# A change to a kernel

A Trainium2 kernel in Tile for eight cores. Each change is traced through the code before it is run; then its result is given, and at the end why.

## The inputs

From the reference program:

~~~python
D_MODEL = 2048
BATCH = 1
SEQ = 512
DEPTH = 1
MIX_WIDTH = D_MODEL
HG_DK = 128
HG_DV = 128
HG_HEADS = (MIX_WIDTH // 2) // HG_DV
HG_K = HG_HEADS * HG_DK
HG_V = HG_HEADS * HG_DV
GDN_DK = 128
GDN_DV = 128
GDN_HEADS = (MIX_WIDTH - HG_V) // GDN_DV
GDN_K = GDN_HEADS * GDN_DK
GDN_V = GDN_HEADS * GDN_DV
CONV_W = 4
CHUNK = 64
D_FF = 4 * D_MODEL
N_DIR = 2
EPS = 1e-6
IN_SPLITS = (HG_K, HG_K, HG_K, HG_V, HG_V,
             GDN_K, GDN_K, GDN_V, GDN_V,
             N_DIR * GDN_HEADS, N_DIR * GDN_HEADS)
IN_COLS = sum(IN_SPLITS)
kernel_name = "hymba_style_hgrn2_gated_deltanet_encoder_layer"
_first_inputs = setup_float32
_narrow_inputs = setup_float32
~~~

The reference program's inputs, by name, type and shape, before any split over the cores:

~~~text
x: bfloat16 [1, 512, 2048]
norm1_w: bfloat16 [1, 2048]
w_in: bfloat16 [1, 2048, 9248]
hg_lb_logits_fwd: bfloat16 [2, 1024]
hg_lb_logits_bwd: bfloat16 [2, 1024]
hg_norm_w: bfloat16 [1, 128]
gdn_conv_w: bfloat16 [1, 4, 3072]
gdn_a_log: bfloat16 [1, 2, 8]
gdn_dt_bias: bfloat16 [1, 2, 8]
gdn_norm_w: bfloat16 [1, 128]
w_out: bfloat16 [1, 2048, 2048]
norm2_w: bfloat16 [1, 2048]
w_mlp_in: bfloat16 [1, 2048, 8192]
w_mlp_out: bfloat16 [1, 8192, 2048]
final_norm_w: bfloat16 [2048]
~~~

## The kernel

This version passes the check below. Parts that the changes do not touch are left out, as marked.

~~~python
from contextlib import ExitStack
import numpy as np
import ml_dtypes
import concourse.bass as bass
import concourse.tile as tile
from concourse import mybir
ALL8 = ("core_a", "core_b", "hbm")
GROUPS = [list(range(8))]
BF = mybir.dt.bfloat16
F32 = mybir.dt.float32
U8 = mybir.dt.uint8
ACT = mybir.ActivationFunctionType
ALU = mybir.AluOpType
P, T, D, KT = 128, 512, 2048, 16
EPS = 1e-6
S_HQ, S_HFF, S_HFB, S_HI, S_HG, S_GQ, S_GK, S_GV, S_GZ = range(9)
def input_shard_spec():
    return {
        "hg_lb_logits_fwd": (None, ALL8),
        "hg_lb_logits_bwd": (None, ALL8),
        "gdn_a_log": (None, None, ALL8),
        "gdn_dt_bias": (None, None, ALL8),
# ... lines 23 to 28 left out
    }
def _const_bf():
    i = np.arange(P)
    ident = np.eye(P)
    s, t = i[:, None], i[None, :]
    neg_f = np.where(s <= t, 0.0, -1e9)
    neg_b = np.where(s >= t, 0.0, -1e9)
    tf, tb = s <= t, s >= t
    return np.concatenate([ident, neg_f, neg_b, tf, tb, ~tf, ~tb], 1).astype(ml_dtypes.bfloat16)
def _const_u8():
    r = np.arange(P)
    parts = []
# ... lines 41 to 52 left out
def kernel(tc, ins, outs):
    nc = tc.nc
    out = outs[0]
    V, S, G, PE = nc.vector, nc.scalar, nc.gpsimd, nc.tensor
# ... lines 57 to 61 left out
    with ExitStack() as top:
        wp = top.enter_context(tc.sbuf_pool(name="wp", bufs=1))
        cp = top.enter_context(tc.sbuf_pool(name="cp", bufs=1))
# ... lines 65 to 67 left out
        cq = ph1.enter_context(tc.sbuf_pool(name="cq", bufs=1))
        xst = ExitStack()
        xp = xst.enter_context(tc.sbuf_pool(name="xp", bufs=1))
        NB = {"s": 3, "h": 2, "a": 1}
        def psg(name, shape=(P, 512), dt=F32, tag="s"):
            return pp.tile(list(shape), dt, name=name, tag=tag, bufs=NB[tag])
        def psm(name, shape=(P, 512), dt=F32):
            return pp.tile(list(shape), dt, name=name, tag="mm", bufs=2)
        x = ins["x"]
        rows = cq.tile([64, P], BF, name="rows")
        cbf = cp.tile([P, cbf_np.shape[1]], BF, name="cbf")
        S.dma_start(out=cbf[:, 0:128], in_=cbf_d[:, 0:128])
        S.dma_start(out=rows[0:8, :], in_=ins["norm1_w"][0, :].rearrange("(a b) -> a b", b=P))
        S.preload_act_table_set("natural_log_exp_and_others")
        xq = xp.tile([P, 2, 1024], BF, name="xq")
# ... lines 83 to 85 left out
        ident = cbf[:, 0:128]
        neg = [cbf[:, 128:256], cbf[:, 256:384]]
        w_in = ins["w_in"]
        wst = {}
        EV = KT * 256 + 32
        pair = {}
        def load_stream(si):
            n_ = len(wst)
            if n_ % 2 == 0:
                pair[0] = winp.tile([P, EV], BF, name=f"wpair{n_ // 2}", tag=f"pair{n_ // 2}")
            t_ = pair[0][:, (n_ % 2) * 2048:(n_ % 2) * 2048 + 2048].rearrange("p (k c) -> p k c", c=P)
            nc.sync.dma_start(out=t_, in_=w_in[0, :, bass.ds(pid * P + si * 1024, P)].rearrange("(k p) c -> p k c", p=P))
            wst[si] = t_
        load_stream(S_GK)
        whi = winp.tile([P, KT, P], BF, name="whi", tag="whi")
        wba = winp.tile([P, KT, 32], BF, name="wba", tag="wba")
        scal = cq.tile([P, 4], BF, name="scal")
        nc.sync.dma_start(out=cbf[:, 128:], in_=cbf_d[:, 128:])
        rows2 = cq.tile([32, P], BF, name="rows2")
# ... lines 105 to 109 left out
        cu = cq.tile([P, cu_np.shape[1]], U8, name="cu")
        nc.sync.dma_start(out=cu[:], in_=cu_d[:, :])
        G.dma_start(out=rows2[12:14, :], in_=ins["norm2_w"][0, :].rearrange("(a b) -> a b", b=P))
        G.dma_start(out=rows2[14:15, :], in_=ins["hg_norm_w"][:, :])
        G.dma_start(out=rows2[15:16, :], in_=ins["gdn_norm_w"][:, :])
        G.dma_start(out=rows2[16:18, :], in_=ins["hg_lb_logits_fwd"][:, :])
        G.dma_start(out=rows2[18:20, :], in_=ins["hg_lb_logits_bwd"][:, :])
        tri = [cbf[:, 384:512], cbf[:, 512:640]]
        ntri = [cbf[:, 640:768], cbf[:, 768:896]]
        epsc = cp.tile([P, 2], F32, name="epsc")
        G.memset(epsc[:, 0:1], EPS)
        G.memset(epsc[:, 1:2], 128 * EPS)
        ones1 = cq.tile([P, P], BF, name="ones1")
        G.memset(ones1[:], 1.0)
        ones128 = cq.tile([P, P], BF, name="ones128")
        G.memset(ones128[:], 128.0)
        onesm = cp.tile([P, P], BF, name="onesm")
        G.memset(onesm[:], 1.0 / 128)
        zer = cq.tile([P, P], BF, name="zer")
        G.memset(zer[:], 0.0)
        rsF = cq.tile([P, T], BF, name="rsF")
        G.memset(rsF[:], 1.0)
        G.memset(rsF[:].rearrange("p (n c) -> p n c", c=128)[:, :, 0:1], 0.0)
        rsB = cq.tile([P, T], BF, name="rsB")
        G.memset(rsB[:], 1.0)
        G.memset(rsB[:].rearrange("p (n c) -> p n c", c=128)[:, :, 127:128], 0.0)
        rps = psg("rps", (P, 64), BF, "a")
        PE.transpose(rps[:, 0:8], rows[0:8, :], ident[0:8, 0:8])
        n1T = cq.tile([P, 8], F32, name="n1T")
        V.tensor_copy(n1T[:], rps[:, 0:8])
        def zero_bank(ap_):
            PE.matmul(ap_, zer[:], zer[:].unsqueeze(1).broadcast_to([P, 4, P]), start=True, stop=False, skip_group_check=True)
        hts = [winp.tile([P, 4, 2, 4, P], BF, name=f"ht{a}", tag=f"ht{a}") for a in range(2)]
        KA = [f * 8 + a * 4 + j for a in range(2) for j in range(4) for f in range(2)]
        KO = KA[::-1]
        def hk(kt):
            return hts[(kt % 8) // 4][:, :, kt // 8, kt % 4, :]
        ss1 = cp.tile([P, 4], F32, name="ss1")
        rstd1 = cp.tile([P, 1], F32, name="rstd1")
        junk = xp.tile([P, 1024], BF, name="junk")
        junk2 = xp.tile([P, 1024], BF, name="junk2")
        vhg = winp.tile([P, 4, P], BF, name="vhg")
        bg = winp.tile([P, 4, 4], F32, name="bg")
        hs = [xp.tile([P, 4, P], BF, name=f"hs{a}") for a in range(2)]
        bgp = psg("bgp", (P, 4, 32), tag="h")
        def bg_mm(a):
            for tt in range(4):
                for kt in KA[8 * a:8 * a + 8]:
                    PE.matmul(bgp[:, tt, :], hk(kt)[:, tt, :], wba[:, kt, :], start=a + tt == 0 and kt == KA[0], stop=kt == KA[-1], skip_group_check=True)
        ET_ = mybir.EngineType
        with tc.collective(replica_groups=GROUPS, shared_outs=[hts[0][:], hts[1][:]], sems=2) as cc, \
# ... lines 161 to 170 left out
            for a in range(2):
# ... lines 172 to 175 left out
                inc = cc.remote_dma_broadcast_einops(hts[a][:].rearrange("p t f j c -> p (t f) j c"), hs[a][:], remote_sem=cc.sems[a], repeat="R p j c -> S p R j c")
                cc.wait_inc(cc.sems[a], inc, acquire=[hts[a][:]])
            wps = psg("warm", tag="h")
            for i in range(10):
# ... lines 180 to 182 left out
            if True:
# ... lines 184 to 189 left out
                xown = cp.tile([P, 4, 256], BF, name="xown")
# ... lines 191 to 193 left out
                wo = wp.tile([P, KT, 256], BF, name="wo")
                nc.sync.dma_start(out=wo[:], in_=ins["w_out"][0].rearrange("(k p) c -> p k c", p=P))
                w1 = wp.tile([P, KT, 1024], BF, name="w1", tag="w1")
                for h in range(4):
                    nc.sync.dma_start(out=w1[:, 4 * h:4 * h + 4, :], in_=ins["w_mlp_in"][0, 512 * h:512 * h + 512, :].rearrange("(k p) c -> p k c", p=P))
                fnw = cp.tile([P, 256], BF, name="fnw")
                nc.sync.dma_start(out=fnw[:], in_=ins["final_norm_w"][0:256].partition_broadcast(P))
        xst.close()
        sp = ph1.enter_context(tc.sbuf_pool(name="sp", bufs=1, reuse_waits="tile"))
        rp2 = psg("rp2", (P, 64), BF, "a")
        PE.transpose(rp2[:, 0:20], rows2[0:20, :], ident[0:20, 0:20])
        cols = cp.tile([P, 20], F32, name="cols")
        V.tensor_copy(cols[:], rp2[:, 0:20])
        n2T = cols[:, 12:14]
        hgn, gdnn = cols[:, 14:15], cols[:, 15:16]
        CL = -40.0
        def tmp(name, tag, bufs):
            return sp.tile([P, T], F32, name=name, tag=tag, bufs=bufs)
        def proj(si, name, tag, bufs):
            ps = psm(name)
            for kt in KO:
                PE.matmul(ps[:], wst[si][:, kt, :], hk(kt), start=kt == KO[0], stop=kt == KO[-1])
            u = tmp(name + "_u", tag, bufs)
            with tc.high_priority(2000):
                V.tensor_scalar(u[:], ps[:], CL, None, op0=ALU.max)
            return u
        dg = cq.tile([P, 12, P], BF, name="dg")
        for i in (4, 5, 6, 7, 0, 1, 2, 3, 8, 9, 10, 11):
            V.tensor_scalar(dg[:, i, :], ident, cols[:, i:i + 1], None, op0=ALU.mult)
        def stream(si, name):
            ps = psm(name)
            ko = KA if si == S_GK else KO
            for kt in ko:
                PE.matmul(ps[:], wst[si][:, kt, :], hk(kt), start=kt == ko[0], stop=kt == ko[-1])
            u = sp.tile([P, T + 3], BF, name=name + "_pad", tag="upad", bufs=2)
            G.memset(u[:, 0:2], 0.0)
            G.memset(u[:, T + 2:T + 3], 0.0)
            with tc.high_priority(2000):
                S.copy(u[:, 2:T + 2], ps[:])
            return u
        def conv(u, name, cidx):
            pc = psg(name + "_c", tag="a")
            for j in range(4):
                PE.matmul(pc[:], dg[:, cidx * 4 + j, :], u[:, j:j + T], start=j == 0, stop=j == 3)
            return pc
        def conv_stream(si, name, cidx, outdt, pc=None):
# ... lines 240 to 243 left out
            o = uc if outdt == F32 else sp.tile([P, T], outdt, name=name + "_s")
# ... lines 245 to 251 left out
        def l2n(oe, name, ones, eps):
            o, rn = oe
            sq = sp.tile([P, T], BF, name=name + "_sq", tag="sq", bufs=2)
            S.activation(sq[:], o[:], ACT.Square)
            pn = psg(name + "_n", tag="a")
            PE.matmul(pn[:], ones[:], sq[:], start=True, stop=True)
            S.activation(rn[:], pn[:], ACT.Ln, bias=eps)
            S.activation(rn[:], rn[:], ACT.Exp, scale=-0.5)
            r = sp.tile([P, T], BF, name=name + "_nb")
            V.tensor_tensor(out=r[:], in0=o[:], in1=rn[:], op=ALU.mult)
            return r
        gk_u = sp.tile([P, T + 3], BF, name="gk_pad", tag="upad", bufs=2)
# ... lines 264 to 267 left out
        with tc.manual_schedule(engines={ET_.PE, ET_.Activation, ET_.DVE}):
# ... lines 269 to 281 left out
        kn_sq = sp.tile([P, T], BF, name="kn_sq", tag="sq", bufs=2)
        kn = sp.tile([P, T], BF, name="kn_nb")
# ... lines 284 to 297 left out
        beta = sp.tile([P, 4, 2], F32, name="beta")
# ... lines 299 to 302 left out
        nbeta = sp.tile([P, 4, 2], F32, name="nbeta")
        V.tensor_scalar(nbeta[:], beta[:], -1.0, None, op0=ALU.mult)
        za = sp.tile([P, 4, 2], F32, name="za")
        V.tensor_tensor(out=za[:], in0=bg[:, :, 2:4], in1=scal[:, 2:4].unsqueeze(1).broadcast_to([P, 4, 2]), op=ALU.add)
        ab = sp.tile([P, 4, 2], F32, name="ab")
        V.scalar_tensor_tensor(out=ab[:], in0=za[:], scalar=-1.0, in1=za[:], op0=ALU.mult, op1=ALU.max)
        S.activation(ab[:], ab[:], ACT.Exp, scale=-1.0)
        S.activation(ab[:], ab[:], ACT.Ln, bias=1.0)
        sfp = sp.tile([P, 4, 2], F32, name="sfp")
        V.scalar_tensor_tensor(out=sfp[:], in0=za[:], scalar=0.0, in1=ab[:], op0=ALU.max, op1=ALU.add)
        ea = sp.tile([P, 2], F32, name="ea")
        S.activation(ea[:], scal[:, 0:2], ACT.Exp)
        g = sp.tile([P, 2, 4], F32, name="g")
        V.scalar_tensor_tensor(out=g[:].rearrange("p d c -> p c d"), in0=sfp[:], scalar=-1.0,
                               in1=ea[:].unsqueeze(1).broadcast_to([P, 4, 2]), op0=ALU.mult, op1=ALU.mult)
        g3 = sp.tile([P, 3, 8], BF, name="g3")
        gr = sp.tile([P, 2, 8], F32, name="gr")
        gv = g[:].rearrange("p d c -> p (d c)")
        V.tensor_copy(g3[:, 0, :], gv)
        V.tensor_tensor(out=gr[:, 0, :], in0=gv, in1=g3[:, 0, :], op=ALU.subtract)
        V.tensor_copy(g3[:, 1, :], gr[:, 0, :])
        V.tensor_tensor(out=gr[:, 1, :], in0=gr[:, 0, :], in1=g3[:, 1, :], op=ALU.subtract)
        V.tensor_copy(g3[:, 2, :], gr[:, 1, :])
        pcg = psg("pcg", (P, 2, 3, 4))
        for d in range(2):
            for i_, lh in enumerate((tri[d], ntri[d], ones1[:])):
                for k_ in range(3):
                    PE.matmul(pcg[:, d, i_, :], lh, g3[:, k_, d * 4:d * 4 + 4], start=k_ == 0, stop=k_ == 2)
        ngc = sp.tile([P, 2, 4], F32, name="ngc")
        V.tensor_scalar(ngc[:], pcg[:, :, 0, :], -1.0, None, op0=ALU.mult)
        ec = sp.tile([P, 2, 3, 4], F32, name="ec")
        S.activation(ec[:], pcg[:], ACT.Exp)
        egB, ET = [], []
        for d in range(2):
            pb = psg(f"gcB{d}", (P, 4, P))
            for c in range(4):
                for k_ in range(3):
                    PE.matmul(pb[:, c, :], g3[:, k_, d * 4 + c:d * 4 + c + 1].broadcast_to([P, P]), tri[d], start=c + k_ == 0, stop=False, skip_group_check=True)
            e_ = sp.tile([P, T], BF, name=f"egB{d}")
            S.activation(e_[:], pb[:].rearrange("p c t -> p (c t)"), ACT.Exp)
            egB.append(e_)
            for c in range(4):
                PE.matmul(pb[:, c, :], ident, neg[d], start=False, stop=True, skip_group_check=True)
            et = sp.tile([P, 4, P], BF, name=f"ET{d}")
            for c in range(4):
                S.activation(et[:, c, :], pb[:, c, :], ACT.Exp, bias=ngc[:, d, c:c + 1])
            ET.append(et)
        xn2T = cp.tile([P, 2, 4, P], BF, name="xn2T")
        idf2 = cp.tile([P, P], F32, name="idf2")
        G.tensor_copy(idf2[:], ident)
        pG = psg("pG", (P, 4, P))
        for c in range(4):
            PE.matmul(pG[:, c, :], kn[:, c * P:(c + 1) * P], kn[:, c * P:(c + 1) * P], start=True, stop=True)
        nat = []
        for d in range(2):
            n_ = sp.tile([P, 4, P], BF, name=f"nat{d}")
# ... lines 359 to 364 left out
        kT = sp.tile([P, 4, P], BF, name="kT")
        S.copy(kT[:], pk[:])
        kd, kst = [], []
        for d in range(2):
            a_ = sp.tile([P, 4, P], BF, name=f"kd{d}")
            G.tensor_tensor(out=a_[:], in0=kT[:], in1=ec[:, d, 0, :].unsqueeze(2).broadcast_to([P, 4, P]), op=ALU.mult)
            b_ = sp.tile([P, 4, P], BF, name=f"kst{d}")
# ... lines 372 to 374 left out
        X, Z, Y = [], [], []
        with tc.issue_after(x_sent):
            for d in range(2):
                x_ = sp.tile([P, 4, P], BF, name=f"X{d}")
                z_ = sp.tile([P, 4, P], BF, name=f"Z{d}")
                y_ = sp.tile([P, 4, P], BF, name=f"Y{d}")
# ... lines 381 to 385 left out
                Y.append(y_)
        def colsel(t_, l, par):
            sz = 1 << l
            return t_[:].rearrange("p c (j b s) -> p (c j) b s", b=2, s=sz)[:, :, par, :]
        def lmask(l, kind):
            m = cu[:, (l * 2 + kind) * 64:(l * 2 + kind) * 64 + 64]
            return m
        def mview(ap_, l):
            return ap_.rearrange("p c (j s) -> p (c j) s", s=1 << l)
        cum = cq.tile([P, 14, 4, 64], U8, name="cum")
        with tc.issue_after(x_sent):
            G.tensor_copy(cum[:], cu[:, 0:896].rearrange("p (a b) -> p a b", b=64).unsqueeze(2).broadcast_to([P, 14, 4, 64]))
        def halfc(t_, l, par):
            return t_.rearrange("p (j b s) -> p j b s", b=2, s=1 << l)[:, :, par, :]
        for d in range(2):
# ... lines 401 to 430 left out
        dl = sp.tile([P, 2], F32, name="dl")
        V.tensor_tensor(out=dl[:], in0=cols[:, 16:20:2], in1=cols[:, 17:20:2], op=ALU.subtract)
        V.tensor_scalar(dl[:], dl[:], CL, None, op0=ALU.max)
        lbt = sp.tile([P, 2], F32, name="lbt")
        S.activation(lbt[:], dl[:], ACT.Exp, scale=-1.0)
        S.activation(lbt[:], lbt[:], ACT.Ln, bias=1.0)
        nlk = sp.tile([P, 2], F32, name="nlk")
        V.scalar_tensor_tensor(out=nlk[:], in0=dl[:], scalar=-1.0, in1=lbt[:], op0=ALU.mult, op1=ALU.subtract)
        S.activation(lbt[:], lbt[:], ACT.Exp, scale=-1.0)
        qx, kx, alph, Sref, aT = [], [], [], [], []
        scale_q = 128.0 ** -0.5
        hb_, hm_, hd_ = [], [], []
        for d, si in ((0, S_HFF), (1, S_HFB)):
# ... lines 444 to 463 left out
        vt = sp.tile([P, 4, P], BF, name="vt")
# ... lines 465 to 471 left out
        for d in range(2):
            qk_ = sp.tile([P, 4, P], BF, name=f"qkT{d}")
            V.tensor_tensor(out=qk_[:], in0=pQ[:], in1=ET[d][:], op=ALU.mult)
            qkT.append(qk_)
            qe_ = sp.tile([P, T], BF, name=f"qe{d}")
# ... lines 477 to 479 left out
        for d in range(2):
# ... lines 481 to 483 left out
            n_ = sp.tile([P, 4, P], BF, name=f"nw{d}")
# ... lines 485 to 490 left out
        vn = [sp.tile([P, 4, P], BF, name=f"vn{d}") for d in range(2)]
# ... lines 492 to 499 left out
        for step in range(4):
            for d in range(2):
# ... lines 502 to 505 left out
                nmm = 2 if step > 0 else 1
                def omm(lh, rh):
                    cnt_o[c] += 1
                    PE.matmul(po[:, c, :], lh, rh, start=step + d == 0, stop=cnt_o[c] == (4 if c in (1, 2) else 3), skip_group_check=True)
                if step > 0:
                    omm(Sb[d][:], qe[d][:, c * P:(c + 1) * P])
                if step < 3:
                    pkv = psg(f"pkv{step}{d}", (P, P), tag="a")
                    PE.matmul(pkv[:], kst[d][:, c, :], vn[d][:, c, :], start=True, stop=True)
                    sb_ = sp.tile([P, P], BF, name=f"S{step}{d}", tag=f"S{d}", bufs=2)
# ... lines 516 to 522 left out
        for tt in range(4):
# ... lines 524 to 527 left out
        KB = [[(1, 0, 1), (2, 0, 2), (3, 0, 3)], [(2, 3, 4), (1, 2, 4), (0, 0, 4)]]
        for d in range(2):
# ... lines 530 to 539 left out
            fx = sp.tile([P, 68], F32, name=f"fx{d}")
# ... lines 541 to 550 left out
            k_ = sp.tile([P, T], BF, name=f"kx{d}")
            S.activation(k_[:], m_[:], ACT.Exp, scale=-1.0, bias=nlk[:, d:d + 1])
            k4 = k_[:].rearrange("p (n c) -> p n c", c=32)
            ks_ = sp.tile([P, T], BF, name=f"ksx{d}", tag="ksx", bufs=1)
            G.tensor_tensor(out=ks_[:].rearrange("p (n c) -> p n c", c=32), in0=k4, in1=fx[:, 16:32].unsqueeze(2).broadcast_to([P, 16, 32]), op=ALU.mult)
            ko = {}
            for i, j0, j1 in KB[d]:
                ko[i] = sp.tile([P, 4, (j1 - j0) * 32], BF, name=f"ko{d}{i}")
# ... lines 559 to 566 left out
            kt_ = sp.tile([P, 4, P], BF, name=f"kxT{d}")
# ... lines 568 to 572 left out
            sr = sp.tile([P, 4, P], BF, name=f"Sref{d}")
            kv0, kv1, kv2 = [kvp[:, n, :] for n in rng]
            _, n1, n2 = rng
            st = 1 if d == 0 else -1
            S.copy(sr[:, n1, :], kv0)
            u_ = sp.tile([P, P], F32, name=f"U{d}")
            V.tensor_copy(u_[:], kv0)
            V.scalar_tensor_tensor(out=u_[:], in0=u_[:], scalar=fx[:, 32 + n1:33 + n1], in1=kv1, op0=ALU.mult, op1=ALU.add)
            G.tensor_copy(sr[:, n2, :], u_[:])
            V.scalar_tensor_tensor(out=sr[:, n2 + st, :], in0=u_[:], scalar=fx[:, 32 + n2:33 + n2], in1=kv2, op0=ALU.mult, op1=ALU.add)
            Sref.append(sr)
        uq = proj(S_HQ, "hq", "th", 8)
        Lq = tmp("Lq", "th", 8)
        S.activation(Lq[:], uq[:], ACT.Exp, scale=-1.0)
        S.activation(Lq[:], Lq[:], ACT.Ln, bias=1.0)
        pxo = psg("pxo", (P, 2, 4, P), BF, "a")
        for j in range(2):
            for tt in range(4):
                PE.transpose(pxo[:, j, tt, :], xown[:, tt, j * P:(j + 1) * P], ident)
            S.activation(xn2T[:, j], pxo[:, j], ACT.Copy, scale=n2T[:, j:j + 1])
        for d in range(2):
            df, fx, k_, ko = hd_[d], fxs[d], kxs[d], kos[d]
            V.tensor_tensor(out=df[:], in0=df[:], in1=Lq[:], op=ALU.subtract)
            S.activation(df[:], df[:], ACT.Exp)
            q_ = sp.tile([P, T], BF, name=f"qx{d}")
            V.scalar_tensor_tensor(out=q_[:], in0=uq[:], scalar=scale_q, in1=df[:], op0=ALU.mult, op1=ALU.mult)
            q4 = q_[:].rearrange("p (n c) -> p n c", c=32)
            qi = sp.tile([P, T], BF, name=f"qi{d}")
            G.tensor_tensor(out=qi[:].rearrange("p (n c) -> p n c", c=32), in0=q4, in1=fx[:, 0:16].unsqueeze(2).broadcast_to([P, 16, 32]), op=ALU.mult)
            qx.append(qi)
            pa = psg(f"pa{d}", (P, 4, P), tag="h")
            zero_bank(pa[:])
            for n in range(16):
                if d == 1 and n % 4 == 0:
                    continue
                o_ = (n % 4) * 32
                PE.matmul(pa[o_:o_ + 32, n // 4, o_:o_ + 32], k_[:, n * 32:n * 32 + 32], q_[:, n * 32:n * 32 + 32], start=False, stop=True, skip_group_check=True, tile_position=(0, o_))
            for i, j0, j1 in KB[d]:
                for c in range(4):
                    PE.matmul(pa[j0 * 32:j1 * 32, c, i * 32:i * 32 + 32], ko[i][:, c, :], q_[:, c * 128 + i * 32:c * 128 + i * 32 + 32], start=False, stop=True,
                              skip_group_check=True, tile_position=(0, j0 * 32))
            a_ = sp.tile([P, 4, P], BF, name=f"aT{d}")
            with tc.issue_after(x_sent):
                G.memset(a_[:], 0.0)
            V.copy_predicated(a_[:], cu[:, 896 + d * 128:1024 + d * 128].unsqueeze(1).broadcast_to([P, 4, P]), pa[:])
            aT.append(a_)
        poh = psg("po_hg", tag="h")
        zero_bank(poh[:].rearrange("p (c t) -> p c t", c=4))
        for p4 in range(4):
            PE.matmul(poh[:, p4 * P:(p4 + 1) * P], vhg[:, p4, :], aT[0][:, p4, :], start=False, stop=False, skip_group_check=True)
            PE.matmul(poh[:, p4 * P:(p4 + 1) * P], vhg[:, p4, :], aT[1][:, p4, :], start=False, stop=False, skip_group_check=True)
        for n in range(4):
            sl = slice(n * P, n * P + P)
            if n > 0:
                PE.matmul(poh[:, sl], Sref[0][:, n, :], qx[0][:, sl], start=False, stop=n == 3, skip_group_check=True)
            if n < 3:
                PE.matmul(poh[:, sl], Sref[1][:, n, :], qx[1][:, sl], start=False, stop=True, skip_group_check=True)
        mixh = [cp.tile([P, 2, P], BF, name=f"mixh{h}") for h in range(2)]
        mixg = [cp.tile([P, 2, P], BF, name=f"mixg{h}") for h in range(2)]
        HSEL = [slice(1, 3), slice(0, 4, 3)]
        def c4(t_):
            return t_.rearrange("p (c t) -> p c t", c=4)
        def norm_stat(po_ap, name, ptag):
            sq = sp.tile([P, T], BF, name=name + "_osq", tag="sq", bufs=2)
            S.activation(sq[:], po_ap, ACT.Square)
            pn = psg(name + "_on", tag=ptag)
            PE.matmul(pn[:], onesm[:], sq[:], start=True, stop=True)
            rn = tmp(name + "_orn", "tn", 2)
            S.activation(rn[:], pn[:], ACT.Ln, bias=epsc[:, 0:1])
            return rn
        def gate_h(ps_ap, u, L, w, nw_, h):
            uh, Lh, wh = c4(u[:])[:, HSEL[h], :], c4(L[:])[:, HSEL[h], :], c4(w[:])[:, HSEL[h], :]
            with tc.high_priority(1000):
                V.tensor_scalar(uh, ps_ap, CL, None, op0=ALU.max)
                S.activation(Lh, uh, ACT.Exp, scale=-1.0)
                S.activation(Lh, Lh, ACT.Ln, bias=1.0)
                V.tensor_scalar(wh, uh, nw_, None, op0=ALU.mult)
        def norm_end(po_ap, rn, L, w, dst, h):
            rh = c4(rn[:])[:, HSEL[h], :]
            V.scalar_tensor_tensor(out=rh, in0=rh, scalar=0.5, in1=c4(L[:])[:, HSEL[h], :], op0=ALU.mult, op1=ALU.add)
            S.activation(rh, rh, ACT.Exp, scale=-1.0)
            wh = c4(w[:])[:, HSEL[h], :]
            V.tensor_tensor(out=wh, in0=c4(po_ap)[:, HSEL[h], :], in1=wh, op=ALU.mult)
            V.tensor_tensor(out=dst, in0=wh, in1=rh, op=ALU.mult)
        pog = po[:].rearrange("p c t -> p (c t)")
        rng_ = norm_stat(pog, "gdn", "a")
        rnh = norm_stat(poh[:], "hgo", "h")
        ug = tmp("gz_u", "tg", 2)
        gL = sp.tile([P, T], F32, name="gz_L")
        gw = ug
        ps = psm("gz")
        for kt in KO:
            PE.matmul(ps[:], wst[S_GZ][:, kt, :], hk(kt), start=kt == KO[0], stop=kt == KO[-1])
        for h in range(2):
            gate_h(c4(ps[:])[:, HSEL[h], :], ug, gL, gw, gdnn, h)
            norm_end(pog, rng_, gL, gw, mixg[h][:], h)
        uh_ = tmp("hg_u", "tg", 2)
        hL = sp.tile([P, T], F32, name="hg_L")
        hw = uh_
        for h in range(2):
            ps = psm(f"hg{h}", (P, 2, P))
            for kt in KO:
                PE.matmul(ps[:], wst[S_HG][:, kt, :], hk(kt)[:, HSEL[h]], start=kt == KO[0], stop=kt == KO[-1])
            gate_h(ps[:], uh_, hL, hw, hgn, h)
            norm_end(poh[:], rnh, hL, hw, mixh[h][:], h)
        ph1.close()
        sp = top.enter_context(tc.sbuf_pool(name="s2", bufs=1, reuse_waits="tile"))
        w2 = [winp.tile([P, 16, 256], BF, name=f"w2_{h}", tag=f"ht{h}")[:] for h in range(2)] + [sp.tile([P, 16, 256], BF, name=f"w2_{h}")[:] for h in (2, 3)]
        def load_w2(h, eng):
            w2v = ins["w_mlp_out"][0].rearrange("(r f p) c -> p f r c", r=8, p=P)
            return [eng.dma_start(out=w2[h][:, 8 * j:8 * j + 8, :], in_=w2v[:, 2 * h + j, :, :]) for j in range(2)]
        ex = [winp.tile([P, EV], BF, name=f"ex1_{j}", tag=f"pair{j}") for j in range(2)]
        evg, evh = [[ex[j][:, h * 2048:(h + 1) * 2048].rearrange("p (r c t) -> p r c t", r=8, c=2) for h in range(2)] for j in range(2)]
        ev2 = [winp.tile([P, EV], BF, name=f"ev2_{h}", tag=f"pair{2 + h}")[:, 0:4096].rearrange("p (r j c t) -> p r j c t", r=8, j=2, c=2) for h in range(2)]
        x2 = sp.tile([P, 4, 256], F32, name="x2")
        ss2 = sp.tile([P, 4], F32, name="ss2")
        HT = [(1, 2), (0, 3)]
        ops = {}
        ssg = cp.tile([P, 8, 8], BF, name="ssg")
        x2s = [cp.tile([P, 2, 2, P], BF, name=f"x2s{h}") for h in range(2)]
        with tc.collective(replica_groups=GROUPS, shared_outs=[*evg, *evh, *ev2, ssg[:]], sems=7) as cc:
            for h in range(2):
                inc = cc.remote_dma_broadcast_einops(evg[h], mixg[h][:], remote_sem=cc.sems[h], repeat="R p c t -> S p R c t")
                cc.wait_inc(cc.sems[h], inc, acquire=[evg[h]])
            for h in range(2):
                inc = cc.remote_dma_broadcast_einops(evh[h], mixh[h][:], remote_sem=cc.sems[2 + h], repeat="R p c t -> S p R c t")
                cc.wait_inc(cc.sems[2 + h], inc, acquire=[evh[h]])
            for part in range(2):
                for h in range(2):
                    src = (evg, evh)[part][h]
                    for j in range(2):
                        if part == 0:
                            ops[h, j] = psg(f"op{h}{j}", (P, 2, P), tag="a" if h + j == 2 else "s")
                        for r in range(8):
                            PE.matmul(ops[h, j][:], wo[:, 8 * (1 - part) + r, j * P:(j + 1) * P], src[:, r, :, :],
                                      start=part == 0 and r == 0, stop=part == 1 and r == 7)
            for h in range(2):
                for j in range(2):
                    V.scalar_tensor_tensor(out=x2s[h][:, j, :, :], in0=ops[h, j][:], scalar=n2T[:, j:j + 1], in1=xn2T[:, j, HSEL[h], :], op0=ALU.mult, op1=ALU.add)
                inc = cc.remote_dma_broadcast_einops(ev2[h], x2s[h][:], remote_sem=cc.sems[4 + h], repeat="R p j c t -> S p R j c t")
                cc.wait_inc(cc.sems[4 + h], inc, acquire=[ev2[h]])
            with tc.issue_after(cc.last_trigger.ins):
                for h in range(4):
                    load_w2(h, G)
            for h in range(2):
                ox = sp.tile([P, 2, 2, P], F32, name=f"ox{h}", tag="ox", bufs=2)
                for j in range(2):
                    S.copy(ox[:, j], ops[h, j][:])
                for i_, tt in enumerate(HT[h]):
                    px = psg(f"x2T{tt}", (P, 2, P), tag="h")
                    for j in range(2):
                        PE.transpose(px[:, j, :], ox[:, j, i_, :], idf2[:])
                    V.tensor_tensor(out=x2[:, tt, :], in0=px[:].rearrange("p j c -> p (j c)"), in1=xown[:, tt, :], op=ALU.add)
                    jk2 = sp.tile([P, 256], F32, name=f"jk2{tt}", tag="jk2", bufs=2)
                    S.activation(jk2[:], x2[:, tt, :], ACT.Square, accum_out=ss2[:, tt:tt + 1])
            sss = cp.tile([P, 8], BF, name="sss")
            V.tensor_copy(sss[:, 0:4], ss2[:])
            V.tensor_tensor(out=sss[:, 4:8], in0=ss2[:], in1=sss[:, 0:4], op=ALU.subtract)
            inc = cc.remote_dma_broadcast_einops(ssg[:], sss[:], remote_sem=cc.sems[6], repeat="R p a -> S p R a")
            cc.wait_inc(cc.sems[6], inc, acquire=[ssg[:]])
        sst = sp.tile([P, 4], F32, name="sst")
        r2 = sp.tile([P, 4], F32, name="r2")
        hid = winp.tile([P, EV], BF, name="hid", tag="pair0")[:, 0:4096].rearrange("p (a b c) -> p a b c", a=2, b=8)
        hidg = [sp.tile([P, 8, 2, 256], BF, name=f"hidg{q_}")[:] for q_ in range(7)]
        hidg.append(winp.tile([P, EV], BF, name="hidg7", tag="pair1")[:, 0:4096].rearrange("p (a b c) -> p a b c", a=8, b=2))
        with tc.collective(replica_groups=GROUPS, shared_outs=hidg, sems=8) as cc:
            for h in range(2):
                for f in range(8):
                    ps = psm(f"mi{h}{f}", (P, 2, P))
                    for kt in range(KT):
                        PE.matmul(ps[:], w1[:, kt, f * P:(f + 1) * P], ev2[h][:, kt // 2, kt % 2], start=kt == 0, stop=kt == KT - 1)
                    rl = sp.tile([P, 256], F32, name=f"rl{h}{f}", tag="rl", bufs=2)
                    S.activation(rl[:], ps[:].rearrange("p c t -> p (c t)"), ACT.Relu)
                    V.tensor_tensor(out=hid[:, h, f, :], in0=rl[:], in1=rl[:], op=ALU.mult)
                    if f % 2:
                        q_ = h * 4 + f // 2
                        inc = cc.remote_dma_broadcast_einops(hidg[q_], hid[:, h, f - 1:f + 1, :], remote_sem=cc.sems[q_], repeat="R p f t -> S p R f t")
                        cc.wait_inc(cc.sems[q_], inc, acquire=[hidg[q_]])
            V.reduce_sum(sst[:], ssg[:].rearrange("p r (h t) -> p t r h", h=2), axis=mybir.AxisListType.XY)
            V.tensor_scalar(r2[:], sst[:], 1.0 / D, EPS, op0=ALU.mult, op1=ALU.add)
            V.reciprocal(r2[:], r2[:])
        fint = wp.tile([P, 4, 8, 258], BF, name="fint", tag="w1")
        ET_ = mybir.EngineType
        with tc.collective(replica_groups=GROUPS, shared_outs=[fint[:]], sems=4) as cc, \
                tc.manual_schedule(engines={ET_.PE, ET_.DVE, ET_.Activation}):
            def mlp_out(n_, tt):
                h, i_ = n_ // 2, n_ % 2
                ps = psg(f"mo{tt}", (P, 256))
                for q_ in range(4):
                    for fj in range(2):
                        for r in range(8):
                            PE.matmul(ps[:], hidg[h * 4 + q_][:, r, fj, i_ * P:(i_ + 1) * P], w2[q_][:, fj * 8 + r, :],
                                      start=q_ + fj + r == 0, stop=q_ == 3 and fj == 1 and r == 7)
                y = sp.tile([P, 256], F32, name=f"y{tt}", tag="y", bufs=2)
                V.scalar_tensor_tensor(out=y[:], in0=ps[:], scalar=r2[:, tt:tt + 1], in1=x2[:, tt, :], op0=ALU.mult, op1=ALU.add)
                fs = sp.tile([P, 258], BF, name=f"fs{tt}", tag="fs", bufs=4)
                jk = sp.tile([P, 256], F32, name=f"jk{tt}", tag="jk2", bufs=2)
                sf = sp.tile([P, 2], F32, name=f"sf{tt}", tag="sf", bufs=2)
                S.activation(jk[:], y[:], ACT.Square, accum_out=sf[:, 0:1])
                V.tensor_tensor(out=fs[:, 0:256], in0=y[:], in1=fnw[:], op=ALU.mult)
                V.tensor_copy(fs[:, 256:257], sf[:, 0:1])
                V.tensor_tensor(out=fs[:, 257:258], in0=sf[:, 0:1], in1=fs[:, 256:257], op=ALU.subtract)
                inc = cc.remote_dma_broadcast_einops(fint[:, n_], fs[:], remote_sem=cc.sems[n_], repeat="R p c -> S p R c")
                cc.wait_inc(cc.sems[n_], inc, acquire=[fint[:, n_]])
            def final(n_, tt):
                rf = sp.tile([P, 1], F32, name=f"rf{tt}", tag="rf", bufs=2)
                V.reduce_sum(rf[:], fint[:, n_, :, 256:258], axis=mybir.AxisListType.XY)
                S.activation(rf[:], rf[:], ACT.Ln, scale=1.0 / D, bias=epsc[:, 0:1])
                S.activation(rf[:], rf[:], ACT.Exp, scale=-0.5)
                o_ = sp.tile([P, 8, 256], BF, name=f"o{tt}", tag="o", bufs=2)
                V.tensor_scalar(o_[:, 0:4, :], fint[:, n_, 0:4, 0:256], rf[:, 0:1], None, op0=ALU.mult)
                S.activation(o_[:, 4:8, :], fint[:, n_, 4:8, 0:256], ACT.Copy, scale=rf[:, 0:1])
                nc.sync.dma_start(out=out[0, tt * P:(tt + 1) * P, 0:1024], in_=o_[:, 0:4, :].rearrange("p r c -> p (r c)"))
                nc.sync.dma_start(out=out[0, tt * P:(tt + 1) * P, 1024:2048], in_=o_[:, 4:8, :].rearrange("p r c -> p (r c)"))
# ... lines 787 to 793 left out
~~~

## The check

Each version is built for the chip and then run in the instruction-level simulator with its race detector on. The run must end, and the outputs must be finite and agree with the reference within bounds. A version can fail by a data race, a semaphore race, a deadlock, NaN or inf, wrong values, a read of memory that it has not written, or a refusal by the build. The simulator fills memory that was never written with NaN and refuses most reads of bytes that still belong to an earlier tile. Tile gives a tile its slot at its first write; tiles of one tag take their slots in the order in which the code first writes them, while other ready work may be reordered; a deadlock over slots is found when the kernel is built. The race detector takes semaphore waits and drains, with what follows from them, as order. Queue order serves between TensorE's matmuls and transposes, except in the row-tile case below; on another engine it does not order a compute instruction's write after an earlier compute instruction's read, whatever the distance. It also counts as data races, when nothing orders them, two engines on one PSUM bank and 32-partition quadrant, reads included; two matmuls from different row tiles of one tiling mode into one bank and quadrant; and two Pool instructions in which different Q7 cores both read or both write the same 16 partitions, the cores being counted from each operand's start partition. A wait on an engine's compute instruction covers its earlier compute instructions. Most reads of SBUF or PSUM bytes last written under another tensor's name are refused, padding included.

## Change 1, to the kernel above

~~~diff
--- before.py
+++ after.py
@@ -125,8 +125,6 @@
         G.memset(ones128[:], 128.0)
         onesm = cp.tile([P, P], BF, name="onesm")
         G.memset(onesm[:], 1.0 / 128)
-        zer = cq.tile([P, P], BF, name="zer")
-        G.memset(zer[:], 0.0)
         rsF = cq.tile([P, T], BF, name="rsF")
         G.memset(rsF[:], 1.0)
         G.memset(rsF[:].rearrange("p (n c) -> p n c", c=128)[:, :, 0:1], 0.0)
@@ -137,8 +135,6 @@
         PE.transpose(rps[:, 0:8], rows[0:8, :], ident[0:8, 0:8])
         n1T = cq.tile([P, 8], F32, name="n1T")
         V.tensor_copy(n1T[:], rps[:, 0:8])
-        def zero_bank(ap_):
-            PE.matmul(ap_, zer[:], zer[:].unsqueeze(1).broadcast_to([P, 4, P]), start=True, stop=False, skip_group_check=True)
         hts = [winp.tile([P, 4, 2, 4, P], BF, name=f"ht{a}", tag=f"ht{a}") for a in range(2)]
         KA = [f * 8 + a * 4 + j for a in range(2) for j in range(4) for f in range(2)]
         KO = KA[::-1]
@@ -315,19 +311,17 @@
         g = sp.tile([P, 2, 4], F32, name="g")
         V.scalar_tensor_tensor(out=g[:].rearrange("p d c -> p c d"), in0=sfp[:], scalar=-1.0,
                                in1=ea[:].unsqueeze(1).broadcast_to([P, 4, 2]), op0=ALU.mult, op1=ALU.mult)
-        g3 = sp.tile([P, 3, 8], BF, name="g3")
+        g3 = sp.tile([P, 2, 8], BF, name="g3")
         gr = sp.tile([P, 2, 8], F32, name="gr")
         gv = g[:].rearrange("p d c -> p (d c)")
         V.tensor_copy(g3[:, 0, :], gv)
         V.tensor_tensor(out=gr[:, 0, :], in0=gv, in1=g3[:, 0, :], op=ALU.subtract)
         V.tensor_copy(g3[:, 1, :], gr[:, 0, :])
-        V.tensor_tensor(out=gr[:, 1, :], in0=gr[:, 0, :], in1=g3[:, 1, :], op=ALU.subtract)
-        V.tensor_copy(g3[:, 2, :], gr[:, 1, :])
         pcg = psg("pcg", (P, 2, 3, 4))
         for d in range(2):
             for i_, lh in enumerate((tri[d], ntri[d], ones1[:])):
-                for k_ in range(3):
-                    PE.matmul(pcg[:, d, i_, :], lh, g3[:, k_, d * 4:d * 4 + 4], start=k_ == 0, stop=k_ == 2)
+                for k_ in range(2):
+                    PE.matmul(pcg[:, d, i_, :], lh, g3[:, k_, d * 4:d * 4 + 4], start=k_ == 0, stop=k_ == 1)
         ngc = sp.tile([P, 2, 4], F32, name="ngc")
         V.tensor_scalar(ngc[:], pcg[:, :, 0, :], -1.0, None, op0=ALU.mult)
         ec = sp.tile([P, 2, 3, 4], F32, name="ec")
@@ -336,7 +330,7 @@
         for d in range(2):
             pb = psg(f"gcB{d}", (P, 4, P))
             for c in range(4):
-                for k_ in range(3):
+                for k_ in range(2):
                     PE.matmul(pb[:, c, :], g3[:, k_, d * 4 + c:d * 4 + c + 1].broadcast_to([P, P]), tri[d], start=c + k_ == 0, stop=False, skip_group_check=True)
             e_ = sp.tile([P, T], BF, name=f"egB{d}")
             S.activation(e_[:], pb[:].rearrange("p c t -> p (c t)"), ACT.Exp)
@@ -585,11 +579,6 @@
         Lq = tmp("Lq", "th", 8)
         S.activation(Lq[:], uq[:], ACT.Exp, scale=-1.0)
         S.activation(Lq[:], Lq[:], ACT.Ln, bias=1.0)
-        pxo = psg("pxo", (P, 2, 4, P), BF, "a")
-        for j in range(2):
-            for tt in range(4):
-                PE.transpose(pxo[:, j, tt, :], xown[:, tt, j * P:(j + 1) * P], ident)
-            S.activation(xn2T[:, j], pxo[:, j], ACT.Copy, scale=n2T[:, j:j + 1])
         for d in range(2):
             df, fx, k_, ko = hd_[d], fxs[d], kxs[d], kos[d]
             V.tensor_tensor(out=df[:], in0=df[:], in1=Lq[:], op=ALU.subtract)
@@ -601,28 +590,30 @@
             G.tensor_tensor(out=qi[:].rearrange("p (n c) -> p n c", c=32), in0=q4, in1=fx[:, 0:16].unsqueeze(2).broadcast_to([P, 16, 32]), op=ALU.mult)
             qx.append(qi)
             pa = psg(f"pa{d}", (P, 4, P), tag="h")
-            zero_bank(pa[:])
-            for n in range(16):
-                if d == 1 and n % 4 == 0:
-                    continue
-                o_ = (n % 4) * 32
-                PE.matmul(pa[o_:o_ + 32, n // 4, o_:o_ + 32], k_[:, n * 32:n * 32 + 32], q_[:, n * 32:n * 32 + 32], start=False, stop=True, skip_group_check=True, tile_position=(0, o_))
-            for i, j0, j1 in KB[d]:
+            def diag():
+                for n in range(16):
+                    if d == 1 and n % 4 == 0:
+                        continue
+                    o_ = (n % 4) * 32
+                    PE.matmul(pa[o_:o_ + 32, n // 4, o_:o_ + 32], k_[:, n * 32:n * 32 + 32], q_[:, n * 32:n * 32 + 32], start=d == 0 and n < 4, stop=True, skip_group_check=True, tile_position=(0, o_))
+            if d == 0:
+                diag()
+            for i, j0, j1 in KB[d][::-1]:
                 for c in range(4):
-                    PE.matmul(pa[j0 * 32:j1 * 32, c, i * 32:i * 32 + 32], ko[i][:, c, :], q_[:, c * 128 + i * 32:c * 128 + i * 32 + 32], start=False, stop=True,
+                    PE.matmul(pa[j0 * 32:j1 * 32, c, i * 32:i * 32 + 32], ko[i][:, c, :], q_[:, c * 128 + i * 32:c * 128 + i * 32 + 32], start=d == 1 and i == 0 and c == 0, stop=True,
                               skip_group_check=True, tile_position=(0, j0 * 32))
+            if d == 1:
+                diag()
             a_ = sp.tile([P, 4, P], BF, name=f"aT{d}")
             with tc.issue_after(x_sent):
                 G.memset(a_[:], 0.0)
             V.copy_predicated(a_[:], cu[:, 896 + d * 128:1024 + d * 128].unsqueeze(1).broadcast_to([P, 4, P]), pa[:])
             aT.append(a_)
         poh = psg("po_hg", tag="h")
-        zero_bank(poh[:].rearrange("p (c t) -> p c t", c=4))
-        for p4 in range(4):
-            PE.matmul(poh[:, p4 * P:(p4 + 1) * P], vhg[:, p4, :], aT[0][:, p4, :], start=False, stop=False, skip_group_check=True)
-            PE.matmul(poh[:, p4 * P:(p4 + 1) * P], vhg[:, p4, :], aT[1][:, p4, :], start=False, stop=False, skip_group_check=True)
-        for n in range(4):
+        for n in (1, 2, 0, 3):
             sl = slice(n * P, n * P + P)
+            PE.matmul(poh[:, sl], vhg[:, n, :], aT[0][:, n, :], start=n == 1, stop=False, skip_group_check=True)
+            PE.matmul(poh[:, sl], vhg[:, n, :], aT[1][:, n, :], start=False, stop=False, skip_group_check=True)
             if n > 0:
                 PE.matmul(poh[:, sl], Sref[0][:, n, :], qx[0][:, sl], start=False, stop=n == 3, skip_group_check=True)
             if n < 3:
@@ -632,49 +623,42 @@
         HSEL = [slice(1, 3), slice(0, 4, 3)]
         def c4(t_):
             return t_.rearrange("p (c t) -> p c t", c=4)
-        def norm_stat(po_ap, name, ptag):
-            sq = sp.tile([P, T], BF, name=name + "_osq", tag="sq", bufs=2)
-            S.activation(sq[:], po_ap, ACT.Square)
-            pn = psg(name + "_on", tag=ptag)
+        def gate_stream(si, name, nw_, h):
+            ps = psm(f"{name}{h}", (P, 2, P))
+            for kt in KO:
+                PE.matmul(ps[:], wst[si][:, kt, :], hk(kt)[:, HSEL[h]], start=kt == KO[0], stop=kt == KO[-1])
+            u = sp.tile([P, 2, P], F32, name=f"{name}_u{h}", tag="tg", bufs=4)
+            L = sp.tile([P, 2, P], F32, name=f"{name}_L{h}", tag="tL", bufs=4)
+            with tc.high_priority(1000):
+                V.tensor_scalar(u[:], ps[:], CL, None, op0=ALU.max)
+                S.activation(L[:], u[:], ACT.Exp, scale=-1.0)
+                S.activation(L[:], L[:], ACT.Ln, bias=1.0)
+                V.tensor_scalar(u[:], u[:], nw_, None, op0=ALU.mult)
+            return u, L
+        def norm(po_ap, name, ptag, uL, dst, h):
+            w, L = uL
+            pa_ = c4(po_ap)[:, HSEL[h], :]
+            sq = sp.tile([P, 2, P], BF, name=f"{name}_osq{h}", tag="sq2", bufs=2)
+            S.activation(sq[:], pa_, ACT.Square)
+            V.tensor_tensor(out=w[:], in0=pa_, in1=w[:], op=ALU.mult)
+            pn = psg(f"{name}_on{h}", (P, 2, P), tag=ptag)
             PE.matmul(pn[:], onesm[:], sq[:], start=True, stop=True)
-            rn = tmp(name + "_orn", "tn", 2)
+            rn = sp.tile([P, 2, P], F32, name=f"{name}_orn{h}", tag="tn", bufs=2)
             S.activation(rn[:], pn[:], ACT.Ln, bias=epsc[:, 0:1])
-            return rn
-        def gate_h(ps_ap, u, L, w, nw_, h):
-            uh, Lh, wh = c4(u[:])[:, HSEL[h], :], c4(L[:])[:, HSEL[h], :], c4(w[:])[:, HSEL[h], :]
-            with tc.high_priority(1000):
-                V.tensor_scalar(uh, ps_ap, CL, None, op0=ALU.max)
-                S.activation(Lh, uh, ACT.Exp, scale=-1.0)
-                S.activation(Lh, Lh, ACT.Ln, bias=1.0)
-                V.tensor_scalar(wh, uh, nw_, None, op0=ALU.mult)
-        def norm_end(po_ap, rn, L, w, dst, h):
-            rh = c4(rn[:])[:, HSEL[h], :]
-            V.scalar_tensor_tensor(out=rh, in0=rh, scalar=0.5, in1=c4(L[:])[:, HSEL[h], :], op0=ALU.mult, op1=ALU.add)
-            S.activation(rh, rh, ACT.Exp, scale=-1.0)
-            wh = c4(w[:])[:, HSEL[h], :]
-            V.tensor_tensor(out=wh, in0=c4(po_ap)[:, HSEL[h], :], in1=wh, op=ALU.mult)
-            V.tensor_tensor(out=dst, in0=wh, in1=rh, op=ALU.mult)
+            V.scalar_tensor_tensor(out=rn[:], in0=rn[:], scalar=0.5, in1=L[:], op0=ALU.mult, op1=ALU.add)
+            S.activation(rn[:], rn[:], ACT.Exp, scale=-1.0)
+            V.tensor_tensor(out=dst, in0=w[:], in1=rn[:], op=ALU.mult)
         pog = po[:].rearrange("p c t -> p (c t)")
-        rng_ = norm_stat(pog, "gdn", "a")
-        rnh = norm_stat(poh[:], "hgo", "h")
-        ug = tmp("gz_u", "tg", 2)
-        gL = sp.tile([P, T], F32, name="gz_L")
-        gw = ug
-        ps = psm("gz")
-        for kt in KO:
-            PE.matmul(ps[:], wst[S_GZ][:, kt, :], hk(kt), start=kt == KO[0], stop=kt == KO[-1])
         for h in range(2):
-            gate_h(c4(ps[:])[:, HSEL[h], :], ug, gL, gw, gdnn, h)
-            norm_end(pog, rng_, gL, gw, mixg[h][:], h)
-        uh_ = tmp("hg_u", "tg", 2)
-        hL = sp.tile([P, T], F32, name="hg_L")
-        hw = uh_
-        for h in range(2):
-            ps = psm(f"hg{h}", (P, 2, P))
-            for kt in KO:
-                PE.matmul(ps[:], wst[S_HG][:, kt, :], hk(kt)[:, HSEL[h]], start=kt == KO[0], stop=kt == KO[-1])
-            gate_h(ps[:], uh_, hL, hw, hgn, h)
-            norm_end(poh[:], rnh, hL, hw, mixh[h][:], h)
+            ug = gate_stream(S_GZ, "gz", gdnn, h)
+            uh_ = gate_stream(S_HG, "hg", hgn, h)
+            norm(pog, "gdn", "a", ug, mixg[h][:], h)
+            norm(poh[:], "hgo", "h", uh_, mixh[h][:], h)
+        pxo = psg("pxo", (P, 2, 4, P), BF, "a")
+        for j in range(2):
+            for tt in range(4):
+                PE.transpose(pxo[:, j, tt, :], xown[:, tt, j * P:(j + 1) * P], ident)
+            S.activation(xn2T[:, j], pxo[:, j], ACT.Copy, scale=n2T[:, j:j + 1])
         ph1.close()
         sp = top.enter_context(tc.sbuf_pool(name="s2", bufs=1, reuse_waits="tile"))
         w2 = [winp.tile([P, 16, 256], BF, name=f"w2_{h}", tag=f"ht{h}")[:] for h in range(2)] + [sp.tile([P, 16, 256], BF, name=f"w2_{h}")[:] for h in (2, 3)]
@@ -688,48 +672,31 @@
         ss2 = sp.tile([P, 4], F32, name="ss2")
         HT = [(1, 2), (0, 3)]
         ops = {}
+        ox = [sp.tile([P, 2, 2, P], F32, name=f"ox{h}") for h in range(2)]
         ssg = cp.tile([P, 8, 8], BF, name="ssg")
         x2s = [cp.tile([P, 2, 2, P], BF, name=f"x2s{h}") for h in range(2)]
-        with tc.collective(replica_groups=GROUPS, shared_outs=[*evg, *evh, *ev2, ssg[:]], sems=7) as cc:
+        with tc.collective(replica_groups=GROUPS, shared_outs=[*evg, *evh, *ev2], sems=6) as cc:
             for h in range(2):
-                inc = cc.remote_dma_broadcast_einops(evg[h], mixg[h][:], remote_sem=cc.sems[h], repeat="R p c t -> S p R c t")
-                cc.wait_inc(cc.sems[h], inc, acquire=[evg[h]])
+                for i_, (ev, mx) in enumerate(((evg, mixg), (evh, mixh))):
+                    inc = cc.remote_dma_broadcast_einops(ev[h], mx[h][:], remote_sem=cc.sems[2 * h + i_], repeat="R p c t -> S p R c t")
+                    cc.wait_inc(cc.sems[2 * h + i_], inc, acquire=[ev[h]])
             for h in range(2):
-                inc = cc.remote_dma_broadcast_einops(evh[h], mixh[h][:], remote_sem=cc.sems[2 + h], repeat="R p c t -> S p R c t")
-                cc.wait_inc(cc.sems[2 + h], inc, acquire=[evh[h]])
-            for part in range(2):
-                for h in range(2):
-                    src = (evg, evh)[part][h]
+                for j in range(2):
+                    ops[h, j] = psg(f"op{h}{j}", (P, 2, P), tag="a" if h + j == 2 else "s")
+                for part, src in enumerate((evg[h], evh[h])):
                     for j in range(2):
-                        if part == 0:
-                            ops[h, j] = psg(f"op{h}{j}", (P, 2, P), tag="a" if h + j == 2 else "s")
                         for r in range(8):
                             PE.matmul(ops[h, j][:], wo[:, 8 * (1 - part) + r, j * P:(j + 1) * P], src[:, r, :, :],
                                       start=part == 0 and r == 0, stop=part == 1 and r == 7)
-            for h in range(2):
                 for j in range(2):
                     V.scalar_tensor_tensor(out=x2s[h][:, j, :, :], in0=ops[h, j][:], scalar=n2T[:, j:j + 1], in1=xn2T[:, j, HSEL[h], :], op0=ALU.mult, op1=ALU.add)
                 inc = cc.remote_dma_broadcast_einops(ev2[h], x2s[h][:], remote_sem=cc.sems[4 + h], repeat="R p j c t -> S p R j c t")
                 cc.wait_inc(cc.sems[4 + h], inc, acquire=[ev2[h]])
+                for j in range(2):
+                    S.copy(ox[h][:, j], ops[h, j][:])
             with tc.issue_after(cc.last_trigger.ins):
                 for h in range(4):
                     load_w2(h, G)
-            for h in range(2):
-                ox = sp.tile([P, 2, 2, P], F32, name=f"ox{h}", tag="ox", bufs=2)
-                for j in range(2):
-                    S.copy(ox[:, j], ops[h, j][:])
-                for i_, tt in enumerate(HT[h]):
-                    px = psg(f"x2T{tt}", (P, 2, P), tag="h")
-                    for j in range(2):
-                        PE.transpose(px[:, j, :], ox[:, j, i_, :], idf2[:])
-                    V.tensor_tensor(out=x2[:, tt, :], in0=px[:].rearrange("p j c -> p (j c)"), in1=xown[:, tt, :], op=ALU.add)
-                    jk2 = sp.tile([P, 256], F32, name=f"jk2{tt}", tag="jk2", bufs=2)
-                    S.activation(jk2[:], x2[:, tt, :], ACT.Square, accum_out=ss2[:, tt:tt + 1])
-            sss = cp.tile([P, 8], BF, name="sss")
-            V.tensor_copy(sss[:, 0:4], ss2[:])
-            V.tensor_tensor(out=sss[:, 4:8], in0=ss2[:], in1=sss[:, 0:4], op=ALU.subtract)
-            inc = cc.remote_dma_broadcast_einops(ssg[:], sss[:], remote_sem=cc.sems[6], repeat="R p a -> S p R a")
-            cc.wait_inc(cc.sems[6], inc, acquire=[ssg[:]])
         sst = sp.tile([P, 4], F32, name="sst")
         r2 = sp.tile([P, 4], F32, name="r2")
         hid = winp.tile([P, EV], BF, name="hid", tag="pair0")[:, 0:4096].rearrange("p (a b c) -> p a b c", a=2, b=8)
@@ -748,13 +715,25 @@
                         q_ = h * 4 + f // 2
                         inc = cc.remote_dma_broadcast_einops(hidg[q_], hid[:, h, f - 1:f + 1, :], remote_sem=cc.sems[q_], repeat="R p f t -> S p R f t")
                         cc.wait_inc(cc.sems[q_], inc, acquire=[hidg[q_]])
+        fint = wp.tile([P, 4, 8, 258], BF, name="fint", tag="w1")
+        with tc.collective(replica_groups=GROUPS, shared_outs=[fint[:], ssg[:]], sems=5) as cc, \
+                tc.manual_schedule(engines={ET_.PE, ET_.DVE, ET_.Activation}):
+            for h in range(2):
+                for i_, tt in enumerate(HT[h]):
+                    px = psg(f"x2T{tt}", (P, 2, P), tag="h")
+                    for j in range(2):
+                        PE.transpose(px[:, j, :], ox[h][:, j, i_, :], idf2[:])
+                    V.tensor_tensor(out=x2[:, tt, :], in0=px[:].rearrange("p j c -> p (j c)"), in1=xown[:, tt, :], op=ALU.add)
+                    jk2 = sp.tile([P, 256], F32, name=f"jk2{tt}", tag="jk2", bufs=2)
+                    S.activation(jk2[:], x2[:, tt, :], ACT.Square, accum_out=ss2[:, tt:tt + 1])
+            sss = cp.tile([P, 8], BF, name="sss")
+            V.tensor_copy(sss[:, 0:4], ss2[:])
+            V.tensor_tensor(out=sss[:, 4:8], in0=ss2[:], in1=sss[:, 0:4], op=ALU.subtract)
+            inc = cc.remote_dma_broadcast_einops(ssg[:], sss[:], remote_sem=cc.sems[4], repeat="R p a -> S p R a")
+            cc.wait_inc(cc.sems[4], inc, acquire=[ssg[:]])
             V.reduce_sum(sst[:], ssg[:].rearrange("p r (h t) -> p t r h", h=2), axis=mybir.AxisListType.XY)
             V.tensor_scalar(r2[:], sst[:], 1.0 / D, EPS, op0=ALU.mult, op1=ALU.add)
             V.reciprocal(r2[:], r2[:])
-        fint = wp.tile([P, 4, 8, 258], BF, name="fint", tag="w1")
-        ET_ = mybir.EngineType
-        with tc.collective(replica_groups=GROUPS, shared_outs=[fint[:]], sems=4) as cc, \
-                tc.manual_schedule(engines={ET_.PE, ET_.DVE, ET_.Activation}):
             def mlp_out(n_, tt):
                 h, i_ = n_ // 2, n_ % 2
                 ps = psg(f"mo{tt}", (P, 256))
~~~

### Trace

**Step 1. Hunks in order.**
- `zer` and `zero_bank` are removed (cq pool, PE).
- `g3` goes from 3 to 2 bf16 terms. The `pcg` and `gcB{d}` loops run `range(2)`.
- `pxo` (PSUM tag "a") moves after the norms.
- `pa{d}` (PSUM tag "h", one bank) loses its zeroing matmul, and start flags go on its products. `poh` gets `start=n == 1` and the order (1, 2, 0, 3).
- The gates and norms become per-half tiles: tags tg, tL, sq2 and tn, PSUM mm, "a" and "h".
- `ox` becomes two named tiles. The second collective has 6 semaphores, with sends ordered by half.
- x2T, `ssg` and r2 move into the last collective, with 5 semaphores, under `manual_schedule`. The second `ET_` definition goes.

**Step 2. `g3` terms.** The tile is [P, 2, 8], and both slices are written by `V.tensor_copy`. The loops read k_ = 0 and 1, in `pcg` with `stop=k_ == 1`. `gr[:, 1, :]` is no longer written, and its reader is removed too. Two bf16 terms leave a relative residue near 2^-16 or less, small beside bf16 outputs. In `gcB{d}`, `start=c + k_ == 0` still fires once per bank. Nothing fails here.

**Step 3. Start flags for `pa0`.** Is an earlier partial product lost when a start clears bits? `diag()` runs first. For n = 0, 1, 2, 3, o_ is 0, 32, 64, 96, and each start writes rows o_..o_+32, columns o_..o_+32 of c = 0. The Trainium skill's PSUM page gives the cleared region as the bank times the quadrants written, so the four starts clear one quadrant each. For n = 4 (c = 1, o_ = 0) start is False and the bit is clear, so the product overwrites. n = 15 writes c = 3, rows 96..128, columns 96..128. Every row tile is 0, as `tile_position=(0, o_)` shows, so no row-tile conflict arises. The flags are sound for the blocks that are written.

**Step 4. Which blocks of `pa0` are written?** The reversed `KB[0]` gives (3, 0, 3): rows 0..96, columns 96..128; (2, 0, 2): rows 0..64, columns 64..96; (1, 0, 1): rows 0..32, columns 32..64, for each c. With the diagonal, row block j is written in column block i only when j <= i. Rows 32..64, columns 0..32 get no matmul, nor do the other five blocks with j > i. That makes 6 of 16 blocks per chunk, or 24 blocks in the bank. A start clears bits, not data, and writes nothing outside its output.

**Step 5. `pa1`.** The reversed list begins with (0, 0, 4), c = 0, `start=d == 1 and i == 0 and c == 0`: M = 128, so all four quadrants are cleared. Then (1, 2, 4) writes rows 64..128, columns 32..64, and (2, 3, 4) writes rows 96..128, columns 64..96. `diag()` adds the blocks of n % 4 = 1, 2, 3. Rows 0..32, columns 32..128 are not written, and likewise every block with j < i. Accumulation bits are right here too.

**Step 6. Who reads those blocks?** `V.copy_predicated(a_[:], cu[...]..., pa[:])` takes the whole [P, 4, P] operand. Does the mask keep the unwritten blocks from being read? The predicate is itself a streamed operand and selects what is stored in `a_`; the source access pattern still names all 512 columns on 128 partitions. The mask values come from `_const_u8`, partly left out, but they cannot shrink that pattern. Before the change, `zero_bank(pa[:])` wrote all 512 columns under the name `pa{d}`; that writer is gone.

**Step 7. What lies in the blocks?** Tag "h" has `NB["h"]` = 2 slots, already used by `bgp` (P, 4, 32) and `warm` (P, 512), among others. A new tile therefore lands on bytes written under another name, or on never-written NaN. `G.memset(a_[:], 0.0)` fills the destination and does not touch `pa`. The check refuses most reads of bytes last written under another tensor's name, and this read meets that on every schedule, since no instruction writes those blocks under `pa0`. A masked store would keep the values finite, but the read precedes the store.

**Step 8. `poh`.** n = 1 starts with M = 128, clearing the bank in all quadrants. n = 2, 0, 3 overwrite clear columns on their first product, then add. All four 128-column ranges are written, so its full read is covered, unlike `pa`.

**Step 9. Norms.** `S.activation(sq[:], pa_, ...)` and `V.tensor_tensor(... in0=pa_ ...)` read one bank from two engines. Tile orders same-bank pairs within a tensor, which answers the collision warning on the PSUM page. Each DVE product has at most one PSUM input. `gdn_on{h}` takes "a" twice and then `pxo`, in written order, each freed by its ACT reader. Tag tg holds four 1 KiB tiles in place of two of 2 KiB, and tL likewise replaces 4 KiB.

**Step 10. Collectives.** Semaphores `2 * h + i_` run 0..3, then 4 and 5: six. The last has 0..3 for `fint` and 4 for `ssg`: five. Every core sends `sss` before its DVE reaches `V.reduce_sum(sst[:], ssg...)`, so that wait closes no cycle. `ox[h]` is copied before `PE.transpose(px...)`, and `ET_` is still bound by the earlier definition in the same function. `x2` and `r2` are written before `mlp_out` reads them.

**Step 11. Weighing.** The full read of `pa0`, with 24 blocks unwritten under its name, comes first and depends on no timing; `pa1` would repeat it. The one doubt is whether the simulator exempts source elements that the predicate masks, which no printed line grants. The forecast is a refused read of stale PSUM bytes at `copy_predicated`.

Verdict before the run: it reads memory that it has not written, or goes out of bounds (chance of passing: 25 in 100).

### Result

The version read memory that it had not written, or went out of bounds.

~~~text
concourse.bass_interp.WorkerFailure: Worker process crashed during simulation: 1 (exit code 1), 2 (exit code 1), 3 (exit code 1), 4 (exit code 1), 5 (exit code 1), 6 (exit code 1), 7 (exit code 1), 8 (exit code 1)
Worker 1 raised RuntimeError: Attempt to read data for psum tensor pa0_1126 (id: 67) accessed memory that's potentially conflicting with
- hip_956 (line 73, id: 61)
- kv0_1049 (line 73, id: 63)
~~~

## Trying a fix

Steps 4 to 7 found it: pa0_1126 (id 67) is read over blocks that no matmul writes, which still belong to hip_956 (id 61) and kv0_1049 (id 63). The repair reads only written blocks, since `a_` is already zero elsewhere; pa1 needs the mirrored cut.

~~~diff
--- before.py
+++ after.py
@@ -608,5 +608,8 @@
             with tc.issue_after(x_sent):
                 G.memset(a_[:], 0.0)
-            V.copy_predicated(a_[:], cu[:, 896 + d * 128:1024 + d * 128].unsqueeze(1).broadcast_to([P, 4, P]), pa[:])
+            for j in range(4):
+                rs = slice(j * 32, j * 32 + 32)
+                lo, hi = (j * 32, P) if d == 0 else (0, j * 32 + 32)
+                V.copy_predicated(a_[rs, :, lo:hi], cu[rs, 896 + d * 128 + lo:896 + d * 128 + hi].unsqueeze(1).broadcast_to([32, 4, hi - lo]), pa[rs, :, lo:hi])
             aT.append(a_)
         poh = psg("po_hg", tag="h")
~~~

Each row block is read only where the diagonal and `KB` products wrote it, and the skipped blocks keep the zeros of the memset, so `aT` is unchanged whatever the mask holds there. No tile or matmul is added; operands of each copy start in one quadrant. Risks are the access patterns of partial copies, PE reordering around the new start flags, and a fault in the later collectives that this stop hid. Chance of passing: 77 in 100.

The patched version passed the check.

The run confirms that reads cut to the written blocks pass for both directions with the new start flags kept; it was not run on a chip. The patch cures the fault: the unwritten blocks are no longer source operands. It gives up one copy per direction for four, eight in place of two, and takes back no line of the removed zeroing. It does not show that `pa1` alone would have been refused. No other printed place needs mending, since `poh` is written whole.

## Why change 1 failed

The deciding rule is the check's: most reads of bytes last written under another tensor's name are refused, this one included. By the Trainium skill's PSUM page, a start clears bits over a zero region and leaves unwritten data in place, so start flags cannot stand in for a write. Before the change, `zero_bank(pa[:])` wrote the whole bank under the name `pa{d}`.

Whether a chip would be harmed by the failing version is unclear: stale values matter only where the predicate selects an unwritten block, and `_const_u8` is partly left out.

The trace in hindsight. Steps 4, 6 and 7 decided it, and they hold. The recount agrees: per chunk of `pa0`, 4 diagonal and 6 other blocks are written and 6 of 16 are missing, 24 in the bank.

The result settles step 11's doubt: the refusal came although the read is predicated. Step 6 named the left-out mask but did not rest on it. A refusal at `pa1` was not seen in a run. The patched version keeps the start flags of steps 3 and 5 and the reworked `poh`, norms and collectives of steps 8 to 10, and the whole passed in the simulator.

To carry over. When a zeroing matmul is replaced by start flags on partial products, list the blocks the products write and compare them with every later read's full pattern: a start clears bits, not data, and here a predicated source was still counted as read.
